# A change to a kernel

A Trainium2 kernel in raw Bass. Each change is traced through the code before it is run; then its result is given, and at the end why.

## The inputs

From the reference program:

~~~python
D_MODEL = 1024
BATCH = 1
SEQ = 256
DEPTH = 1
HEAD_DIM = 64
QBLOCK = 128
EPS = 1e-5
SWA_HEADS = 8
SWA_KV_HEADS = 2
SWA_WINDOW = 128
DIFF_HEADS = 4
NSA_HEADS = 8
NSA_KV_HEADS = 2
CMP_BLOCK = 32
CMP_STRIDE = 16
CMP_HIDDEN = 256
SEL_BLOCK = 64
SEL_TOPN = 16
SEL_QCHUNK = 32
NSA_WINDOW = 512
BRANCH_WIDTH = 512
N_BRANCHES = 3
N_EXPERTS = 32
TOP_K = 4
D_EXPERT = D_MODEL
SWIGLU_LIMIT = 7.0
SWIGLU_ALPHA = 1.702
MOE_BLOCK = 128
A_Q = SWA_HEADS * HEAD_DIM
A_KV = SWA_KV_HEADS * HEAD_DIM
B_QK = DIFF_HEADS * 2 * HEAD_DIM
B_V = DIFF_HEADS * 2 * HEAD_DIM
C_Q = NSA_HEADS * HEAD_DIM
C_KV = NSA_KV_HEADS * HEAD_DIM
NSA_GATES = NSA_HEADS * 3
MERGE_GATES = N_BRANCHES * D_MODEL
IN_SPLITS = (A_Q, A_KV, A_KV, B_QK, B_QK, B_V, C_Q, C_KV, C_KV, C_KV, C_KV, C_KV, C_KV, NSA_GATES, MERGE_GATES)
IN_WIDTH = sum(IN_SPLITS)
DEPTH_2 = 2
GRID_W = 64
CTX_LEN = 256
N_MOD = 9
D_FF = 2816
NA_HEADS = 8
NA_HEAD_DIM = 64
NA_WIDTH = NA_HEADS * NA_HEAD_DIM
NA_KH = 8
NA_KW = 16
def setup_inputs(seed=0):
    out = dict(first_inputs(seed))
    for name, value in second_inputs(seed + 1).items():
        if name != "x":
            out[name + "_2"] = value
    return out
def setup_inputs(seed=0):
    import zlib
    import numpy as np
    out = dict(_drawn_inputs(seed))
    spreads = {}
    factors = {'b_in': 3.574,
     'sinks': 7.095,
     'diff_lambda': 5.343,
     'cmp_pos': 5.94,
     'cmp_b1': 8.0,
     'cmp_b2': 8.0,
     'router_b': 3.652,
     'exp_b1': 8.0,
     'exp_b2': 8.0,
     'mod_b_2': 3.183,
     'norm_g_2': 3.962,
     'na_rpb_2': 8.0,
     'final_g_2': 2.865}
    for name, (base, spread) in spreads.items():
        noise = np.random.default_rng([zlib.crc32(name.encode()), seed]).standard_normal(out[name].shape)
        drawn = base * np.exp(spread * noise) if base else spread * noise
        out[name] = jnp.asarray(drawn.astype(out[name].dtype))
    for name, factor in factors.items():
        out[name] = (out[name] * factor).astype(out[name].dtype)
    return out
~~~

## The kernel

This version passes the check below. Parts that the changes do not touch are left out, as marked.

~~~python
from contextlib import ExitStack
import numpy as np
import concourse.bass as bass
from concourse import mybir
ALU = mybir.AluOpType
ACT = mybir.ActivationFunctionType
F32 = mybir.dt.float32
F32R = mybir.dt.float32r
BF16 = mybir.dt.bfloat16
I32 = mybir.dt.int32
AX_X = mybir.AxisListType.X
P = 128
D = 1024
T = 256
DC = D // P
TB = T // P
# ... lines 17 to 20 left out
NCMP = (T - 32) // 16 + 1
# ... lines 22 to 25 left out
N_MOD = 9
GRID_W, ROWS = 64, T // 64
# ... lines 28 to 39 left out
CONV_ORDER = (1, 2, 0)
CAP = 64
# ... lines 42 to 57 left out
CONSTS = [("ident", P), ("ones", P), ("before", P), ("iota", P), ("col_mask", GRID_W),
# ... lines 59 to 65 left out
ATT = [(kind, blk, g) for kind in ("swa", "slc", "win", "diff") for blk in range(TB) for g in range(2)]
NA_STEPS = [(blk, pair) for blk in range(TB) for pair in range(4)]
# ... lines 68 to 75 stand in the diff
MOE_UNITS = ("gate0", "up0", "gate0_turn", "gate1", "up0_turn", "up1", "gate1_turn", "up1_turn", "down0",
             "gather0", "down1", "gather1", "result", "resultb")
MOE_PLACES = (0, 1, 2, 3, 2, 1, 0, 2, 3, 1, 1, 0, 3, 2)
MU = {name: n for n, name in enumerate(MOE_UNITS)}
# ... lines 80 to 86 left out
NEXT_SLOTS = tuple(range(TURN_SLOTS, TURN_SLOTS + HIGHS))
MOE_RELEASE = [("units", MU[("gate0", "up0", "gate1", "up1", "down0", "down1")[j // 4]] + 1) if j % 4 == 3
               else ("slots", j // 4 * 3 + j % 4 + 1) for j in range(TURN_SLOTS)]
# ... lines 90 to 95 left out
class Plan:
    def __init__(self):
        self.units, self.n_units = {}, 0
        self.slots, self.stream = {}, []
# ... lines 100 to 102 left out
        self.place, self.landing, self.before = [], [], []
        self.since_mods = 0
        self.holder, self.times, self.places = {}, {}, RING1
        self.split_at, self.split_no = [], {}
# ... lines 107 to 116 left out
    def unit(self, name, n=1):
        self.units[name] = self.n_units
        self.n_units += n
    def load(self, name, sources):
        self.slots[name] = len(self.stream)
        self.stream += sources
    def gemm(self, name, tensor, index, k_chunks, col0, cols, n_units, mods_every=0, mods_end=0, split=False):
        self.unit(name, n_units)
        self.slots[name] = []
        before = self.n_mod_slots
# ... lines 127 to 146 left out
        self.slots[name] = len(self.stream)
        self.released[len(self.stream)] = ("units", self.n_units)
        self.stream.append(("w_in", 0, 0, DC, z * P, 2 * P))
    def mod_slots(self, n):
        for _ in range(n):
            block_, layer, g, _ = MODS[self.n_mod_slots // 4]
# ... lines 153 to 157 left out
def make_plan():
# ... lines 159 to 223 left out
    for e, (f, _) in enumerate(FFNS):
# ... lines 225 to 227 left out
        for ab in range(2):
# ... lines 229 to 251 left out
        if e == 3:
            p.unit("norm9")
            for n in CONV_ORDER:
                p.gemm(f"conv{n}", "conv_w_in", 0, DC, n * D, D, 2, split=True)
            p.gemm("conv_out", "conv_w_out", 0, DC, 0, D, 2)
# ... lines 257 to 259 left out
def mod_buffers():
    at, holder, buffers, earlier = 0, [None] * MOD_SUMS, [], []
    for n, (_, _, _, conds) in enumerate(MODS):
        mine = [(at + c) % MOD_SUMS for c in range(conds)]
        buffers.append(mine)
        earlier.append([holder[b] for b in mine])
        for b in mine:
            holder[b] = n
# ... lines 268 to 288 stand in the diff
    def done(self, ins):
        ins.then_inc(self.sem, 1)
# ... lines 291 to 293 left out
    def link(self, ins):
        self.done(ins)
        self.settle()
    def enter(self, turn, per_turn):
        self.turn, self.per_turn, self.first = turn, per_turn, self.n
    def leave(self, turns):
        assert self.n - self.first == self.per_turn, (self.n - self.first, self.per_turn)
        self.n, self.turn = self.first + turns * self.per_turn, None
def build(nc, ins, out):
    with ExitStack() as ctx:
# ... lines 304 to 306 left out
        def sem(name):
            if name not in sems:
                sems[name] = ctx.enter_context(nc.semaphore(name))
            return sems[name]
# ... lines 311 to 316 left out
        xT = sb("xT", [P, DC, T])
# ... lines 318 to 322 left out
        mod1 = sb("mod1", [P, 6, DC])
        mod2 = sb("mod2", [P, 2, N_MOD, DC, 2])
        mod_sums = sb("mod_sums", [P, MOD_SUMS, D])
# ... lines 326 to 331 left out
        psum = ctx.enter_context(nc.psum_tensor("psum", [P, 4, 1024], F32))
# ... lines 333 to 339 left out
        ident, ones, before = const("ident"), const("ones"), const("before")
# ... lines 341 to 363 left out
        cT = area(0, DC, T)
# ... lines 365 to 403 left out
        h_low = sb_at("h_low", [P, DC, T], F32R, hT_at)
        h_high = sb_at("h_high", [P, DC, T], F32R, arena_at + 4 * 2048)
# ... lines 406 to 412 left out
        def unit(u):
            return psum[:, u % 4, :]
# ... lines 415 to 422 left out
        def await_freed(eng, u, turn=None, per_turn=0, free=None):
            n = u // 4 + 1
            eng.wait_ge((free or psum_free)[u % 4], n if turn is None else turn * (per_turn // 4) + n)
        def await_slot(pe, s):
            pe.wait_ge(landed[PLAN.place[s]], 16 * PLAN.landing[s])
        def await_release(eng, s):
            kind, n = PLAN.released[s]
            eng.wait_ge({"slots": slots_used, "units": psum_full, "mods": sem("mod_slots_used")}[kind], n)
# ... lines 431 to 465 left out
            def unit(self, name):
                return psum[:, self.place(name), :]
            def await_unit(self, eng, name):
                eng.wait_ge(self.full, self.full_base + (self.number(name) + 1))
            def await_freed(self, eng, name):
                eng.wait_ge(self.free[self.place(name)], self.free_base[self.place(name)] + (self.use(name) + 1))
# ... lines 472 to 499 left out
        def load_pair(sp, c, before_turn=None, slots=range(TURN_SLOTS)):
            for j, at in enumerate(slots):
# ... lines 502 to 504 left out
                else:
                    c.await_used(sp, j - RING2)
                src = ins[name][c.experts[e]][half * (DC // 2) + k // 2].rearrange("p (k n) -> p k n", k=2)
                place = PLAN.place[PLAN.moe_slot + j]
                sp.dma_start(slot_ap(PLAN.moe_slot + j), src).then_inc((landed_x if c.x else landed)[place], 16)
# ... lines 510 to 526 left out
        def _(sp):
            def stream(s0, s1):
                for s in range(s0, s1):
                    if PLAN.before[s] is not None:
                        await_release(sp, PLAN.before[s])
                    entry = PLAN.stream[s]
                    sp.dma_start(slot_ap(s, entry[3], entry[5]), source(entry)).then_inc(landed[PLAN.place[s]], 16)
            sp.dma_start(xT[:, :, :], ins["xT"].rearrange("(k p) t -> p k t", p=P)).then_inc(sem("x_landed"), 16)
            stream(0, PLAN.moe_slot)
            def before_first(j):
                if PLAN.before[PLAN.moe_slot + j] is not None:
                    await_release(sp, PLAN.before[PLAN.moe_slot + j])
            load_pair(sp, first_turn(0), before_first)
            with sp.Fori(1, PAIRS) as i:
                load_pair(sp, first_turn(i))
            load_pair(sp, over_turn(busiest_expert(sp)), None, OVER_AT)
            with sp.If(many(sp) > CAP):
                sp.wait_ge(psum_full, PLAN.after_moe)
# ... lines 545 to 556 stand in the diff
            mask = const("col_mask")[:, None, :].broadcast_to([P, TB * 8 * ROWS, GRID_W])
            view = area(15360, TB * 8 * ROWS, GRID_W)
            pool.tensor_tensor(view, view, mask, ALU.add).then_inc(sem("rpb_masked"), 1)
            pool.wait_ge(sem("x_ready"), 7)
# ... lines 561 to 563 left out
        def _(act):
# ... lines 565 to 568 left out
            act.activation(cs2[:, :, :], vec("cond2").rearrange("p (k s) -> p k s", s=2), ACT.Silu).then_inc(
                sem("cond_ready"), 1)
# ... lines 571 to 583 stand in the diff
                await_freed(act, U[f"norm{n}"])
                act.activation(rstd[:, 1, :], rstd[:, 0, :], ACT.Sqrt).then_inc(sem("root_ready"), 1)
            act.wait_ge(sem("x_landed"), 16)
            norm(0, xT[:, :, :], hT[:, :, :])
# ... lines 588 to 598 left out
            def piece(name, z, dst):
                u = U[name]
                await_unit(act, u)
                for j in range(2):
                    last = act.activation(dst[:, j, :], unit(u)[:, j * T:(j + 1) * T], ACT.Identity,
                                          bias=vec("b_in")[:, z + j:z + j + 1])
# ... lines 605 to 628 left out
            def exps(s):
# ... lines 630 to 633 left out
                for j in range(4):
                    src = unit(u)[:, j * T:j * T + kw]
                    last = act.activation(probs[:, s % 2, j * T:j * T + kw], src, ACT.Exp,
                                          bias=stats[:, 1, s, j:j + 1], accum_out=stats[:, 2, s, j:j + 1])
# ... lines 638 to 654 left out
            for b in range(3):
                await_freed(act, U[f"mpiece{4 * b + 3}"])
                some = gm[:, b * DC:(b + 1) * DC, :]
                act.activation(some, some, ACT.Sigmoid).then_inc(sem("merge_gates"), 1)
# ... lines 659 to 666 left out
            act.wait_ge(sem("x_ready"), 1)
            act.dma_start(cT, ins["ctxT"].rearrange("(k p) t -> p k t", p=P)).then_inc(sem("ctx_landed"), 16)
            act.dma_start(b2_rows[0:N_EXPERTS, :], ins["exp_b2"]).then_inc(sem("b2_landed"), 16)
            for k in range(DC):
                if k % 2 == 0:
                    act.wait_ge(sem("h1_whole"), k // 2 + 1)
# ... lines 673 to 680 left out
            for b in range(TB):
                act.wait_ge(sem("top_ready"), b + 1)
                act.activation(route[:, 128 + 32 * b:160 + 32 * b], route[:, 36 * b:36 * b + 32], ACT.Exp,
                               bias=route[:, 88 + b:89 + b]).then_inc(sem("route_exp"), 1)
# ... lines 685 to 695 left out
            def high(c, *slots):
                for j in slots:
                    c.await_used(act, j - HIGHS)
                    c.await_slot(act, j)
                    act.activation(high_ap(j, D), slot_ap(PLAN.moe_slot + j), ACT.Copy).then_inc(
                        sem("expert_high_ready" + c.x), 1)
            def experts(c, last=False, over=False):
# ... lines 703 to 710 left out
                def swish(e):
                    act.wait_ge(sem("gate_clamped" + c.x), c.turn * 2 + (e + 1))
                    act.activation(moe_buf("glu"), moe_buf("gate"), ACT.Silu, scale=ALPHA).then_inc(
# ... lines 714 to 765 left out
            for part in range(4):
                two = slice(2 * part, 2 * part + 2)
                if part % 2 == 0:
                    over_turn().await_freed(act, "result" + "b" * (part // 2))
                act.activation(hT[:, two, :], xT[:, two, :], ACT.Square).then_inc(sem("squares_ready"), 1)
            highs = [0]
            def high_parts(until):
                while highs[0] < len(PLAN.split_at) and PLAN.split_at[highs[0]] < until:
                    m = highs[0]
                    s = PLAN.split_at[m]
                    cols = PLAN.stream[s][5]
# ... lines 777 to 781 left out
                    act.activation(high_ap(m, cols), slot_ap(s, 2, cols), ACT.Copy).then_inc(sem("w_high_ready"), 1)
# ... lines 783 to 785 left out
            act.activation(rstd[:, 1, :], rstd[:, 0, :], ACT.Sqrt).then_inc(sem("root_ready"), 1)
# ... lines 787 to 799 stand in the diff
                    high_parts(ahead_of(name, HIGHS - 1))
                    for half in range(2):
# ... lines 802 to 808 left out
                for n, (c0, nc_) in enumerate(FFN_PASSES):
                    name = f"ffn{e}_b{n}"
# ... lines 811 to 821 left out
            act.wait_ge(sem("x_ready"), 2)
# ... lines 823 to 836 left out
            def projected(name, *parts, most=HIGHS):
                high_parts(ahead_of(name, min(most, HIGHS - 1)))
                for half, (dst, scale) in enumerate(parts):
                    u = U[name] + half
                    await_unit(act, u)
                    act.activation(dst, unit(u).rearrange("p (c t) -> p c t", c=4), ACT.Copy, scale=scale).then_inc(
# ... lines 843 to 845 left out
            act.wait_ge(sem("x_ready"), 4)
# ... lines 847 to 858 left out
            def na_exps(s):
# ... lines 860 to 863 left out
                for j in range(2):
                    last = act.activation(na_probs[:, j, :], unit(u)[:, 512 * j:512 * j + 512], ACT.Exp,
                                          bias=stats[:, 1, s, j:j + 1], accum_out=stats[:, 2, s, j:j + 1])
# ... lines 867 to 899 left out
        def _(pe):
            def gemm(name, k_chunks, n_chunks, operands, parts_ready=None, halves_last=False):
                slots, u0 = PLAN.slots[name], U[name]
                n_units = sum(-(-n // 4) for _, _, n in operands)
                for u in range(n_units):
                    open_unit(pe, u0 + u)
                (rhs, c0, n), = operands
                def products(k, js):
                    w = slot_ap(slots[k // 2], 2, n_chunks * P)
                    for j in js:
                        mm = pe.matmul(unit(u0 + j // 4)[:, (j % 4) * T:(j % 4 + 1) * T],
                                       w[:, k % 2, (c0 + j) * P:(c0 + j + 1) * P], rhs(k),
                                       start=(k == 0 and j % 2 == 0), stop=(k == k_chunks - 1),
                                       skip_group_check=True)
                        if k == k_chunks - 1 and (j % 4 == 3 or j == n - 1):
# ... lines 915 to 920 stand in the diff
                            parts_ready(k)
                        await_slot(pe, slots[k // 2])
                together = k_chunks - 4 if halves_last else k_chunks
# ... lines 924 to 977 stand in the diff
                pe.wait_ge(sem("mod_partials"), n + 1)
                open_unit(pe, u)
                for c in range(conds):
                    for j in range(DC):
                        at = j * conds + c
                        mm = pe.matmul(unit(u)[:, at:at + 1], mod_sums[:, MOD_BUFFERS[n][c], j * P:(j + 1) * P],
                                       ones[:, 0:1], start=True, stop=True)
# ... lines 985 to 988 left out
            def norm(n, squares, before_last=None):
                u = U[f"norm{n}"]
                open_unit(pe, u)
# ... lines 992 to 1002 stand in the diff
                return hT[:, k, :]
# ... lines 1004 to 1012 left out
            for n, (c0, nc_) in enumerate(Z_PASSES):
# ... lines 1014 to 1036 left out
            for m in range(2):
                for half in range(2):
                    await_slot(pe, PLAN.slots["cmp_w1"] + 2 * m + half)
# ... lines 1040 to 1183 left out
            pe.matmul(unit(u)[:, 2 * E:3 * E], ones, mask[:, E:2 * E], start=False, stop=True).then_inc(psum_full, 1)
# ... lines 1185 to 1200 left out
            for name in PLAN.pads:
                open_unit(pe, U[name])
                pe.matmul(unit(U[name])[:, 0:E], before, mask[:, 0:E], start=True, stop=True).then_inc(psum_full, 1)
# ... lines 1204 to 1221 left out
            def experts(c, last=False, over=False):
# ... lines 1223 to 1256 left out
                def result(e, final):
                    c.await_freed(pe, f"gate{e}_turn")
# ... lines 1259 to 1321 left out
            def results_added():
                pe.wait_ge(sem("x_ready"), 2)
                pe.sem_inc(psum_full, U["norm2"] - PLAN.after_moe)
            norm(2, hT, results_added)
# ... lines 1326 to 1343 stand in the diff
                open_unit(pe, u)
                for j in range(2):
                    rows = slice(64 * j, 64 * j + 64)
# ... lines 1347 to 1351 left out
            await_freed(pe, U["even_ctx"])
            na_scores(0)
            await_freed(pe, U["even_vu"])
            await_freed(pe, U["even_ctx"] + 1)
# ... lines 1356 to 1413 left out
            gemm("even_out", DC, DC, [(lambda k: cat[:, k, :], 0, DC)], halves_last=True)
            for e in (2, 3):
                norm(5 + e, hT)
# ... lines 1417 to 1424 stand in the diff
            ffn(4, 10)
            norm(11, hT)
        @block.vector
        def _(dve):
# ... lines 1429 to 1436 left out
            def finish(ins_, u, done):
                free(ins_, u)
                await_freed(dve, u)
                dve.sem_inc(sem(done), 1)
            dve.wait_ge(sem("vecs_landed"), 16)
            dve.wait_ge(sem("cond_ready"), 2)
            def mod_slot(i):
                n, pair = divmod(i, 4)
                block_, layer, g, conds = MODS[n]
# ... lines 1446 to 1452 left out
                for k in (2 * pair, 2 * pair + 1):
                    for c in range(conds):
                        part = mod_sums[:, MOD_BUFFERS[n][c], :]
# ... lines 1456 to 1468 left out
            def modulation(n):
                block_, layer, g, conds = MODS[n]
# ... lines 1471 to 1484 left out
                if g % 3 == 1:
                    await_freed(dve, u)
                    at = (layer * 3 + g // 3) * DC
# ... lines 1488 to 1492 left out
            def root(n, eps):
                u = U[f"norm{n}"]
                await_unit(dve, u)
                free(dve.tensor_scalar(rstd[:, 0, :], unit(u)[:, 0:T], 1.0 / D, eps, ALU.mult, ALU.add), u)
                dve.wait_ge(sem("root_ready"), n + 1)
                link(dve.reciprocal(rstd[:, 0, :], rstd[:, 1, :]))
            def norm(n, src, dst, scale, shift, eps):
                root(n, eps)
# ... lines 1501 to 1522 stand in the diff
            for i in range(4):
                mod_slot(i)
            root(0, EPS1)
            link(dve.tensor_tensor(hT[:, :, :], xT[:, :, :], rstd[:, 0:1, :].broadcast_to([P, DC, T]), ALU.mult))
# ... lines 1527 to 1534 left out
            for k in range(DC):
                last = dve.tensor_scalar(hT[:, k, :], hT[:, k, :], mod1[:, 1, k:k + 1], mod1[:, 0, k:k + 1], ALU.mult,
# ... lines 1537 to 1555 left out
            for m, z in enumerate((Z_KCM, Z_VCM)):
                dst = blocks[:, m, :].rearrange("p (j c) -> p j c", j=16)
                for g in range(2):
                    for odd in range(2):
                        for late in range(2):
                            src = zT[64 * g:64 * g + 64, z, 16 * late:16 * late + 16 * NCMP]
                            src = src.rearrange("p (c x) -> p x c", x=16)[:, odd::2, :]
# ... lines 1563 to 1578 left out
            for b in range(TB):
                cb = const("cmp_bias")[:, None, 16 * b:16 * b + NCMP].broadcast_to([P, 4, NCMP])
                for g in range(2):
                    src = unit(u)[:, 512 * g + 64 * b:512 * g + 64 * b + 64]
                    src = src.rearrange("p (h c) -> p h c", h=4)[:, :, 0:NCMP]
# ... lines 1584 to 1629 left out
            def attended(s):
# ... lines 1631 to 1633 left out
                if kind == "swa":
                    dve.wait_ge(sem("sink_exp"), [a[0] for a in ATT[:s + 1]].count("swa"))
# ... lines 1636 to 1647 left out
                dst = o_nat[:, blk, branch, at:at + 4 * dv]
# ... lines 1649 to 1687 left out
            for br in range(3):
                mods_of(f"branch{br}")
                for half in range(2):
                    u = U[f"branch{br}"] + half
                    gate = gm[:, br * DC + 4 * half:br * DC + 4 * half + 4, :]
                    dst = merged[:, 4 * half:4 * half + 4, :]
                    dve.wait_ge(sem("merge_gates"), br + 1)
                    await_unit(dve, u)
                    if br == 0:
                        free(dve.tensor_tensor(dst, chunks(u), gate, ALU.mult), u)
                        await_freed(dve, u)
                    else:
                        free(dve.tensor_tensor(merge_tmp, chunks(u), gate, ALU.mult), u)
                        await_freed(dve, u)
                        last = dve.tensor_tensor(dst, dst, merge_tmp, ALU.add)
                        if (br, half) == (2, 1):
# ... lines 1704 to 1723 stand in the diff
            total, expd, replaced = small[:, 92:94], small[:, 128:192], small[:, 192:264]
            mask, gate, place = small[:, 264:328], small[:, 328:392], small[:, 392:456]
# ... lines 1726 to 1784 left out
            def select(pair_of, x, done):
                slots = slot_no[:, None, :].broadcast_to([P, 2, CAP])
# ... lines 1787 to 1809 left out
            def low(c, *slots):
                for j in slots:
                    dve.wait_ge(sem("expert_high_ready" + c.x), c.turn * TURN_SLOTS + (j + 1))
                    dve.tensor_tensor(low_ap(PLAN.moe_slot + j, D), slot_ap(PLAN.moe_slot + j),
                                      high_ap(j, D).bitcast(F32), ALU.subtract).then_inc(
# ... lines 1815 to 1820 left out
            def experts(c, steps, last=False, over=False):
                gb, ub, glu = moe_buf("gate", DC), moe_buf("up", DC), moe_buf("glu", DC)
                b1 = VEC_AT["exp_b1"][0]
                def biased(dst, name, e, chunk):
                    bias = vecs[:, bass.ds(c.experts[e] * (2 * DC) + (b1 + chunk), DC)]
# ... lines 1826 to 1842 left out
                def add_result():
                    for half in range(2):
                        name = "result" + "b" * half
                        c.await_unit(dve, name)
                        dst = acc[:, 4 * half:4 * half + 4, :]
# ... lines 1848 to 1873 left out
                low(c, 19)
                select(lambda at: small[:, bass.ds(c.columns + (at + 2), 2)], c.x, steps.link)
                up_half(1)
                low(c, 20, 21, 22, 23)
                if not last:
                    low(c, *NEXT_SLOTS)
                add_result()
            low(first_turn(0), 0, 1, 2, 3)
            most = many(dve)
            with dve.Fori(0, PAIRS) as i:
                steps.enter(i, 7)
                experts(first_turn(i), steps)
# ... lines 1886 to 1894 stand in the diff
                    dve.sem_inc(free_x[q], 1)
                steps_x = Steps(dve, sem("dve_steps_x"))
# ... lines 1897 to 1921 left out
            dve.sem_inc(sem("x_ready"), 1)
            lows, mods_done, at = [0], [4 * L1_MODS], [moe_end]
            def low_parts(until):
                for s in range(at[0], until):
                    if s in PLAN.split_no:
                        m, cols = PLAN.split_no[s], PLAN.stream[s][5]
                        dve.wait_ge(sem("w_high_ready"), m + 1)
                        dve.tensor_tensor(low_ap(s, cols), slot_ap(s, 2, cols), high_ap(m, cols).bitcast(F32),
                                          ALU.subtract).then_inc(sem("w_split"), 1)
# ... lines 1931 to 1951 left out
            def ffn(e, layer, which, between=None):
# ... lines 1953 to 1956 left out
                for n, (c0, nc_) in enumerate(FFN_PASSES):
                    low_parts(ahead_of(f"ffn{e}_b{n}", HIGHS - 1))
                    for half in range(2):
                        k = min(4, nc_ - 4 * half)
                        u = U[f"ffn{e}_b{n}"] + half
                        dst = hm[:, c0 + 4 * half:c0 + 4 * half + k, :]
                        await_freed(dve, U[f"ffn{e}_a{n}"] + half)
                        await_unit(dve, u)
                        free(dve.tensor_tensor(dst, chunks(u, k), dst, ALU.mult), u)
                    low_parts(ahead_of(f"ffn{e}_b{n}"))
                    for half in range(2):
# ... lines 1968 to 1970 left out
                        dve.tensor_tensor(m_low[:, c:c + k, :], hm[:, c:c + k, :],
                                          m_high[:, c:c + k, :].bitcast(F32), ALU.subtract).then_inc(
                            sem("ffn_hidden"), 1)
                    modulations_of(f"ffn{e}_b{n}")
# ... lines 1975 to 1981 stand in the diff
            link(dve.reciprocal(small[:, 0:T], small[:, T:2 * T]))
            for k in range(DC):
                last = dve.scalar_tensor_tensor(xT[:, k, :], xT[:, k, :], vec("final1")[:, k:k + 1], small[:, 0:T],
                                                ALU.mult, ALU.mult)
            link(last)
            ffn(0, 0, 0, lambda: norm2(4, 0, 0, 1))
# ... lines 1988 to 1995 stand in the diff
            low_parts(ahead_of("even_vu"))
            for part in range(H_PARTS):
                low_part(6, part, ctx_scaled, mod2[:, 0, 3, :, 1])
            low_parts(ahead_of("even_ctx", 0))
# ... lines 2000 to 2017 left out
            for s in range(len(NA_STEPS)):
# ... lines 2019 to 2024 left out
                await_unit(dve, u)
# ... lines 2026 to 2032 stand in the diff
            ffn(3, 1, 0)
# ... lines 2034 to 2056 left out
            for part in range(DC // 2):
                u = U["conv0"] + part // 2
                y = conv_y[:, 2 * part:2 * part + 2, :]
                if part % 2 == 0:
                    await_unit(dve, u)
                b = unit(u)[:, 512 * (part % 2):512 * (part % 2) + 512].rearrange("p (c t) -> p c t", c=2)
                last = dve.tensor_tensor(y, b, y, ALU.mult)
                last.then_inc(sem("conv_ready"), 1)
                if part % 2 == 1:
# ... lines 2066 to 2072 stand in the diff
def shape_constants():
    q = np.arange(P)
    c = {}
    c["ident"] = np.eye(P, dtype=np.float32)
    c["ones"] = np.ones((P, P), np.float32)
    c["before"] = (q[:, None] < q[None, :]).astype(np.float32)
# ... lines 2079 to 2103 left out
def kernel(**inputs):
# ... lines 2105 to 2108 left out
    def cols(v):
        v = v.reshape(-1, P)
        return np.ascontiguousarray(v.T)
    def slots(w):
# ... lines 2113 to 2144 left out
    first = GRID_W - 1 - np.arange(GRID_W)
# ... lines 2146 to 2160 left out
    for name, v in arrays.items():
        arrays[name] = v = np.ascontiguousarray(v)
        ins[name] = nc.dram_tensor(f"in_{name}", v.shape, mybir.dt.from_np(v.dtype), kind="ExternalInput").ap()
# ... lines 2164 to 2167 left out
~~~

## The check

Each version is built for the chip and then run in the instruction-level simulator with its race detector on. The run must end, and the outputs must be finite and agree with the reference within bounds. A version can fail by a data race, a semaphore race, a deadlock, NaN or inf, wrong values, a read of memory that it has not written, or a refusal by the build. The simulator fills memory that was never written with NaN and refuses most reads of bytes that still belong to an earlier tile.

## Change 1, to the kernel above

~~~diff
--- before.py
+++ after.py
@@ -68,8 +68,8 @@
 MODS = [(1, 0, g, 1) for g in range(6)] + [(2, layer, g, 2 if (layer, g) < (0, 5) else 1)
                                            for layer in range(2) for g in range(N_MOD)]
 MOD_SUMS = 3
-ATT_MOD_SLOTS = [16 * s // len(ATT) for s in range(len(ATT) + 1)]
-L1_MODS = 6 + 6
+ATT_MOD_SLOTS = [4 * s // len(ATT) for s in range(len(ATT) + 1)]
+L1_MODS = 6 + 3
 PIECE_STEPS = [s for s in range(len(ATT)) if s % 4 != 3]
 MOE_SLOTS = [("exp_w1", e, k, half) for e in range(2) for half in range(2) for k in range(0, DC, 2)] + \
             [("exp_w2", e, k, 0) for e in range(2) for k in range(0, DC, 2)]
@@ -268,21 +268,30 @@
         at += conds
     return buffers, earlier
 MOD_BUFFERS, MOD_BUFFER_BEFORE = mod_buffers()
+GAIN2_BUFFER = [b for b in range(MOD_SUMS) if b not in MOD_BUFFERS[L1_MODS]][0]
 PLAN = make_plan()
 U = PLAN.units
 N_NORMS = 12
 NORM_AFTER = {1: "w_out", 5: "ffn0_out", 7: "even_out", 8: "ffn2_out", 9: "ffn3_out", 10: "conv_out",
               11: "ffn4_out"}
+ADD_SIGNALS = (1, 5, 6)
 ADDS = ["w_out", "ffn0_out", "ffn1_out", "even_out", "ffn2_out", "ffn3_out", "conv_out", "ffn4_out"]
 NORM_SHIFT = {4: (0, 0, 1), 5: (0, 1, 0), 6: (0, 1, 1), 7: (0, 2, 0), 8: (1, 0, 0), 9: (1, 1, 0), 10: (1, 2, 0),
               3: (0, 0, 0)}
-H_PARTS = 4
+PAIRS_OF = tuple((k, k + 1) for k in range(0, DC, 2))
+SINGLES_FIRST = ((0,), (1,)) + PAIRS_OF[1:]
+SINGLES_LAST = PAIRS_OF[:-1] + ((DC - 2,), (DC - 1,))
+H_PARTS = len(SINGLES_FIRST)
 BOUNDARY = 2
 BEFORE_NORM = set(NORM_AFTER.values()) | {"ffn1_out"}
-def in_parts(n):
-    return n in NORM_AFTER or n == 2
+def square_parts(n):
+    if n in NORM_AFTER:
+        return SINGLES_LAST
+    if n == 2:
+        return PAIRS_OF
+    return () if n == 3 else (tuple(range(DC)),)
 def squares_before(n):
-    return sum(4 if in_parts(m) else m != 3 for m in range(n))
+    return sum(len(square_parts(m)) for m in range(n))
 class Steps:
     def __init__(self, eng, sem):
         self.eng, self.sem, self.n, self.per_turn, self.turn, self.first = eng, sem, 0, 0, None, 0
@@ -545,12 +554,12 @@
                 rounds_loop(sp, None, lambda c, last=False: load_pair(sp, c))
                 sp.wait_ge(full_x, TURN_UNITS + ROUND_UNITS * (ROUNDS - 1))
             stream(moe_end, len(PLAN.stream))
-            for part in range(H_PARTS):
+            for part in range(len(PAIRS_OF)):
                 two = slice(2 * part, 2 * part + 2)
                 sp.wait_ge(sem("y_parts"), part + 1)
                 sp.dma_start(out.rearrange("(k p) t -> p k t", p=P)[:, two, :], hT[:, two, :]).then_inc(
                     sem("stored"), 16)
-            sp.wait_ge(sem("stored"), 16 * H_PARTS)
+            sp.wait_ge(sem("stored"), 16 * len(PAIRS_OF))
         @block.gpsimd
         def _(pool):
             pool.wait_ge(sem("rpb_landed"), 16 * ROWS)
@@ -571,13 +580,14 @@
             def norm(n, src, squares):
                 if n in NORM_AFTER:
                     name = NORM_AFTER[n]
-                    for part in range(4):
-                        two = slice(2 * part, 2 * part + 2)
-                        if part % 2 == 0:
-                            act.wait_ge(sem("x_chunks"), 2 * ADDS.index(name) + part // 2 + 1)
+                    for part in SINGLES_LAST:
+                        some = slice(part[0], part[-1] + 1)
+                        if part[-1] in ADD_SIGNALS:
+                            act.wait_ge(sem("x_chunks"),
+                                        len(ADD_SIGNALS) * ADDS.index(name) + ADD_SIGNALS.index(part[-1]) + 1)
                         else:
-                            await_freed(act, U[name] + part // 2)
-                        act.activation(squares[:, two, :], src[:, two, :], ACT.Square).then_inc(
+                            await_freed(act, U[name] + part[-1] // 4)
+                        act.activation(squares[:, some, :], src[:, some, :], ACT.Square).then_inc(
                             sem("squares_ready"), 1)
                 else:
                     act.activation(squares, src, ACT.Square).then_inc(sem("squares_ready"), 1)
@@ -787,13 +797,12 @@
             act.activation(small[:, T:2 * T], small[:, 0:T], ACT.Sqrt).then_inc(sem("root_ready"), 1)
             def split_h(n, whole=hT):
                 layer, which, t = NORM_SHIFT[n]
-                for k in range(DC):
-                    if k % 2 == 0:
-                        act.wait_ge(sem("h_whole"), H_PARTS * (n - 3) + k // 2 + 1)
-                    last = act.activation(h_high[:, k, :], whole[:, k, :], ACT.Identity,
-                                          bias=mod2[:, layer, 3 * which, k, t:t + 1])
-                    if k % 2 == 1:
-                        last.then_inc(sem("h_high_ready"), 1)
+                for part, some in enumerate(SINGLES_FIRST):
+                    act.wait_ge(sem("h_whole"), H_PARTS * (n - 3) + part + 1)
+                    for k in some:
+                        last = act.activation(h_high[:, k, :], whole[:, k, :], ACT.Identity,
+                                              bias=mod2[:, layer, 3 * which, k, t:t + 1])
+                    last.then_inc(sem("h_high_ready"), 1)
             def ffn(e, before_out=None):
                 for n, (c0, nc_) in enumerate(FFN_PASSES):
                     name = f"ffn{e}_a{n}"
@@ -915,6 +924,7 @@
                             mm.then_inc(psum_full, 1)
                     if k % 2 == 1 and k != k_chunks - 1 and js[-1] == n - 1:
                         mm.then_inc(slots_used, 1)
+                    return mm
                 def await_parts(k):
                     if k % 2 == 0:
                         if parts_ready:
@@ -924,54 +934,84 @@
                 for k in range(together):
                     await_parts(k)
                     products(k, range(n))
-                for half in range(2):
-                    for k in range(together, k_chunks):
-                        if half == 0:
-                            await_parts(k)
-                        products(k, range(4 * half, 4 * half + 4))
-            def split_gemm(name, k_chunks, n_chunks, high, low, parts_ready=None, halves_last=False, between=None):
+                for k in range(together, k_chunks):
+                    await_parts(k)
+                    products(k, range(4))
+                if halves_last:
+                    for j in range(4, n):
+                        for k in range(together, k_chunks):
+                            mm = products(k, (j,))
+                        if j == 5:
+                            mm.then_inc(sem("columns_done"), 1)
+            def split_gemm(name, k_chunks, n_chunks, high, low, parts_ready=None, halves_last=False, between=None,
+                           high_ready=None):
                 slots, u0 = PLAN.slots[name], U[name]
-                def products(k, half):
+                def products(k, js, high_first=None):
                     s = slots[k // 2]
                     wh, wl = high_ap(PLAN.split_no[s], n_chunks * P), low_ap(s, n_chunks * P)
-                    for j in range(4 * half, min(4 * half + 4, n_chunks)):
-                        dst = unit(u0 + half)[:, (j % 4) * T:(j % 4 + 1) * T]
-                        cols = slice(j * P, (j + 1) * P)
-                        first, last = k == 0 and j % 2 == 0, k == k_chunks - 1
-                        pe.matmul(dst, wh[:, k % 2, cols], high[:, k, :], start=first, stop=False,
-                                  skip_group_check=True)
-                        pe.matmul(dst, wh[:, k % 2, cols], low[:, k, :], start=False, stop=False,
-                                  skip_group_check=True)
-                        mm = pe.matmul(dst, wl[:, k % 2, cols], high[:, k, :], start=False, stop=last,
-                                       skip_group_check=True)
-                    if last:
+                    def product(j, w, h, first=False, stop=False):
+                        return pe.matmul(unit(u0 + j // 4)[:, (j % 4) * T:(j % 4 + 1) * T],
+                                         w[:, k % 2, j * P:(j + 1) * P], h[:, k, :], start=first, stop=stop,
+                                         skip_group_check=True)
+                    last = k == k_chunks - 1
+                    if high_first:
+                        for j in js:
+                            product(j, wh, high, first=k == 0 and j % 2 == 0)
+                            product(j, wl, high)
+                        high_first()
+                        for j in js:
+                            mm = product(j, wh, low)
+                    else:
+                        for j in js:
+                            product(j, wh, high, first=k == 0 and j % 2 == 0)
+                            product(j, wh, low)
+                            mm = product(j, wl, high, stop=last)
+                    if last and js[-1] in (3, n_chunks - 1):
                         mm.then_inc(psum_full, 1)
-                    if half == 1 and k % 2 == 1 and not last:
+                    elif js[-1] == n_chunks - 1 and k % 2 == 1:
                         mm.then_inc(slots_used, 1)
+                    return mm
                 def await_parts(k):
                     if k % 2 == 0:
                         pe.wait_ge(sem("w_split"), PLAN.split_no[slots[k // 2]] + 1)
-                        if parts_ready:
-                            parts_ready(k)
-                await_parts(0)
+                    if parts_ready:
+                        parts_ready(k)
+                halves = range(4), range(4, n_chunks)
                 for half in range(2):
                     open_unit(pe, u0 + half)
                     for k in range(2):
-                        products(k, half)
+                        if half == 0 and k == 0 and high_ready:
+                            pe.wait_ge(sem("w_split"), PLAN.split_no[slots[0]] + 1)
+                            high_ready()
+                            products(0, halves[0], lambda: parts_ready(0))
+                            continue
+                        if half == 0:
+                            await_parts(k)
+                        products(k, halves[half])
                 if between:
                     between()
                 together = k_chunks - 4 if halves_last else k_chunks
                 for k in range(2, together):
                     await_parts(k)
                     for half in range(2):
-                        products(k, half)
-                for half in range(2):
-                    for k in range(together, k_chunks):
-                        if half == 0:
-                            await_parts(k)
-                        products(k, half)
+                        products(k, halves[half])
+                for k in range(together, k_chunks):
+                    await_parts(k)
+                    products(k, halves[0])
+                if halves_last:
+                    for j in halves[1]:
+                        for k in range(together, k_chunks):
+                            mm = products(k, (j,))
+                        if name in ADDS and j == 5:
+                            mm.then_inc(sem("columns_done"), 1)
             def after_norm(n):
-                return lambda k: pe.wait_ge(sem("h_parts"), H_PARTS * (n - 3) + k // 2 + 1)
+                def parts_ready(k):
+                    for part, some in enumerate(SINGLES_FIRST):
+                        if some[0] == k:
+                            pe.wait_ge(sem("h_parts"), H_PARTS * (n - 3) + part + 1)
+                return parts_ready
+            def first_high(n):
+                return lambda: pe.wait_ge(sem("h_high_ready"), H_PARTS * (n - 3) + 1)
             def mod_sum(n):
                 conds = MODS[n][3]
                 u = U[mod_unit(n)]
@@ -992,11 +1032,12 @@
                 for k in range(DC):
                     if k == DC - 1 and before_last:
                         before_last()
-                    if k % 2 == 0 and (k == 0 or in_parts(n)):
-                        pe.wait_ge(sem("squares_ready"), squares_before(n) + k // 2 + 1)
+                    for part, some in enumerate(square_parts(n)):
+                        if some[0] == k:
+                            pe.wait_ge(sem("squares_ready"), squares_before(n) + part + 1)
                     mm = pe.matmul(unit(u)[:, 0:T], ones, squares[:, k, :], start=(k == 0), stop=(k == DC - 1))
                     if n == 2:
-                        mm = pe.matmul(unit(u)[:, 512:512 + T], mod_sums[:, 0, k * P:(k + 1) * P], squares[:, k, :],
+                        mm = pe.matmul(unit(u)[:, 512:512 + T], mod_sums[:, GAIN2_BUFFER, k * P:(k + 1) * P], squares[:, k, :],
                                        start=(k == 0), stop=(k == DC - 1))
                 mm.then_inc(psum_full, 1)
             def h_rhs(k):
@@ -1326,18 +1367,20 @@
             def ffn(e, normed, norm_between=None):
                 for ab in range(2):
                     for n, (c0, nc_) in enumerate(FFN_PASSES):
+                        first = (ab, n) == (0, 0)
                         split_gemm(f"ffn{e}_{'ab'[ab]}{n}", DC, nc_, h_high, h_low,
-                                   after_norm(normed) if (ab, n) == (0, 0) else None)
+                                   after_norm(normed) if first else None,
+                                   high_ready=first_high(normed) if first else None)
                         mod_sums_of(f"ffn{e}_{'ab'[ab]}{n}")
                 split_gemm(f"ffn{e}_out", FC, DC, m_high, m_low,
-                           lambda k: pe.wait_ge(sem("ffn_hidden"), 6 * e + k // 4 + 1), halves_last=True,
+                           lambda k: k % 4 or pe.wait_ge(sem("ffn_hidden"), 6 * e + k // 4 + 1), halves_last=True,
                            between=(lambda: norm(norm_between, hT)) if norm_between is not None else None)
                 mod_sums_of(f"ffn{e}_out")
             ffn(0, 3, 4)
             ffn(1, 4, 5)
             split_gemm("even_qk", DC, DC, h_high, h_low, after_norm(5))
             split_gemm("even_vu", DC, DC, h_high, h_low, between=lambda: norm(6, ctx_scaled))
-            split_gemm("even_ctx", DC, DC, h_high, h_low, after_norm(6))
+            split_gemm("even_ctx", DC, DC, h_high, h_low, after_norm(6), high_ready=first_high(6))
             def na_scores(s):
                 blk, pair = NA_STEPS[s]
                 u = U[f"na_scores{s}"]
@@ -1417,8 +1460,9 @@
                 ffn(e, 5 + e)
             norm(9, hT)
             for n in CONV_ORDER:
-                split_gemm(f"conv{n}", DC, DC, h_high, h_low, after_norm(9) if n == CONV_ORDER[0] else None,
-                           halves_last=n == CONV_ORDER[-1])
+                first = n == CONV_ORDER[0]
+                split_gemm(f"conv{n}", DC, DC, h_high, h_low, after_norm(9) if first else None,
+                           halves_last=n == CONV_ORDER[-1], high_ready=first_high(9) if first else None)
             gemm("conv_out", DC, DC, [(lambda k: conv_y[:, k, :], 0, DC)],
                  lambda k: pe.wait_ge(sem("conv_ready"), k // 2 + 1), halves_last=True)
             norm(10, hT)
@@ -1501,22 +1545,22 @@
                 parts(n, src, dst, scale, shift)
             def low_part(n, part, whole, shift):
                 dve.wait_ge(sem("h_high_ready"), H_PARTS * (n - 3) + part + 1)
-                for k in (2 * part, 2 * part + 1):
+                for k in SINGLES_FIRST[part]:
                     last = dve.scalar_tensor_tensor(h_low[:, k, :], whole[:, k, :], shift[:, k:k + 1],
                                                     h_high[:, k, :].bitcast(F32), ALU.add, ALU.subtract)
                 last.then_inc(sem("h_parts"), 1)
             def parts(n, src, dst, scale, shift):
-                def scaled(part):
-                    for k in (2 * part, 2 * part + 1):
+                def scaled(some):
+                    for k in some:
                         last = dve.scalar_tensor_tensor(dst[:, k, :], src[:, k, :], scale[:, k:k + 1], rstd[:, 0, :],
                                                         ALU.mult, ALU.mult)
                     return last
                 if n in (1, N_NORMS - 1):
-                    for part in range(H_PARTS):
-                        scaled(part).then_inc(sem("h1_whole" if n == 1 else "y_parts"), 1)
+                    for some in PAIRS_OF:
+                        scaled(some).then_inc(sem("h1_whole" if n == 1 else "y_parts"), 1)
                     return
-                for part in range(H_PARTS):
-                    scaled(part).then_inc(sem("h_whole"), 1)
+                for part, some in enumerate(SINGLES_FIRST):
+                    scaled(some).then_inc(sem("h_whole"), 1)
                     if part:
                         low_part(n, part - 1, dst, shift)
                 low_part(n, H_PARTS - 1, dst, shift)
@@ -1704,20 +1748,23 @@
                             last.then_inc(sem("merged_ready"), 1)
                         else:
                             link(last)
-            def add_to(dst, u0, gate):
+            def add_to(dst, name, gate):
+                u0, before = U[name], ADDS.index(name)
                 for k in range(DC):
                     u = u0 + k // 4
-                    if k % 4 == 0:
+                    if k in (0, DC - 2):
                         await_unit(dve, u)
+                    elif k == 4:
+                        dve.wait_ge(sem("columns_done"), before + 1)
                     last = dve.scalar_tensor_tensor(dst[:, k, :], unit(u)[:, (k % 4) * T:(k % 4 + 1) * T],
                                                     gate[:, k:k + 1], dst[:, k, :], ALU.mult, ALU.add)
                     if k == 3:
                         free(last, u)
-                    elif k % 4 == 1:
+                    elif k in ADD_SIGNALS:
                         last.then_inc(sem("x_chunks"), 1)
                 return last, u
             mods_of("w_out")
-            finish(*add_to(xT, U["w_out"], mod1[:, 2, :]), "x_ready")
+            finish(*add_to(xT, "w_out", mod1[:, 2, :]), "x_ready")
             norm(1, xT[:, :, :], hT[:, :, :], mod1[:, 4, :], mod1[:, 3, :], EPS1)
             E = N_EXPERTS
             vals, top, negmax = small[:, 0:72], small[:, 72:88], small[:, 88:90]
@@ -1886,9 +1933,9 @@
                 steps.leave(PAIRS)
             for k in range(DC):
                 gain = vec("final1")[:, k:k + 1]
-                last = dve.tensor_scalar(mod_sums[:, 0, k * P:(k + 1) * P], ones, gain, gain, ALU.mult, ALU.mult)
+                last = dve.tensor_scalar(mod_sums[:, GAIN2_BUFFER, k * P:(k + 1) * P], ones, gain, gain, ALU.mult, ALU.mult)
             link(last)
-            link(dve.tensor_scalar(mod_sums[:, 0, :], mod_sums[:, 0, :], 1.0 / D, None, ALU.mult))
+            link(dve.tensor_scalar(mod_sums[:, GAIN2_BUFFER, :], mod_sums[:, GAIN2_BUFFER, :], 1.0 / D, None, ALU.mult))
             experts(over_turn(busiest_expert(dve)), steps, over=True)
             with dve.If(most > CAP):
                 for q in range(4):
@@ -1975,7 +2022,7 @@
                 if between:
                     between()
                 low_parts(ahead_of(f"ffn{e}_out"))
-                finish(*add_to((xT, cT)[t], U[f"ffn{e}_out"], mod2[:, layer, 3 * which + 2, :, t]), "x_ready")
+                finish(*add_to((xT, cT)[t], f"ffn{e}_out", mod2[:, layer, 3 * which + 2, :, t]), "x_ready")
                 modulations_of(f"ffn{e}_out")
             parts(3, xT, hT, gain3, mod2[:, 0, 0, :, 0])
             dve.wait_ge(sem("root_ready"), 4)
@@ -1988,8 +2035,8 @@
             ffn(1, 0, 0, lambda: norm2(5, 0, 1))
             low_parts(ahead_of("even_qk"))
             root(6, EPS2)
-            for part in range(H_PARTS):
-                for k in (2 * part, 2 * part + 1):
+            for some in SINGLES_FIRST:
+                for k in some:
                     last = dve.scalar_tensor_tensor(ctx_scaled[:, k, :], cT[:, k, :], mod2[:, 0, 4, k:k + 1, 1],
                                                     rstd[:, 0, :], ALU.mult, ALU.mult)
                 last.then_inc(sem("h_whole"), 1)
@@ -2026,7 +2073,7 @@
                 free(dve.tensor_tensor(na_o[:, blk, P * pair:P * pair + P].rearrange("p (h d) -> p h d", h=2),
                                        chunks(u, 2, HD), wide(stats[:, 2, s, 0:2], HD), ALU.mult), u)
             low_parts(ahead_of("even_ctx"))
-            finish(*add_to(xT, U["even_out"], mod2[:, 0, 5, :, 0]), "x_ready")
+            finish(*add_to(xT, "even_out", mod2[:, 0, 5, :, 0]), "x_ready")
             norm2(7, 0, 2)
             ffn(2, 0, 2)
             norm2(8, 1, 0)
@@ -2066,7 +2113,7 @@
                     dve.wait_ge(sem("conv_ready"), part + 1)
                     dve.sem_inc(psum_free[u % 4], 1)
             low_parts(ahead_of("conv0", BOUNDARY))
-            finish(*add_to(xT, U["conv_out"], mod2[:, 1, 5, :, 0]), "x_ready")
+            finish(*add_to(xT, "conv_out", mod2[:, 1, 5, :, 0]), "x_ready")
             norm2(10, 1, 2)
             ffn(4, 1, 2)
             norm(11, xT[:, :, :], hT[:, :, :], vec("final2"), None, EPS2)
~~~

### Trace

1. Hunks in order.
 - `ATT_MOD_SLOTS` 16→4 and `L1_MODS` 12→9: which modulations run in layer 1.
 - New constants: `GAIN2_BUFFER`, `ADD_SIGNALS`, `SINGLES_FIRST/LAST`, `H_PARTS` 4→5, `square_parts`.
 - SP store loop: `y_parts`, `stored`.
 - ACT `norm`: squares in five parts; `x_chunks`, `squares_ready`.
 - ACT `split_h`: `h_whole`, `h_high_ready`.
 - PE `gemm` and `split_gemm`: column-wise tail, new semaphore `columns_done`, early start on `h_high`.
 - PE `after_norm`, `first_high`, `norm`: waits per part.
 - PE callers: `ffn`, `even_ctx`, `conv`.
 - DVE `low_part`, `parts`, `add_to`, gain matrix in `mod_sums`, ctx scaling.

2. Part counts. `PAIRS_OF` = (0,1),(2,3),(4,5),(6,7). `SINGLES_FIRST` = (0),(1),(2,3),(4,5),(6,7), so `H_PARTS` is 5. `SINGLES_LAST` = (0,1),(2,3),(4,5),(6),(7). The stores and norms 1 and 11 use `PAIRS_OF`: DVE raises `y_parts` four times, SP waits 1..4, then `stored` at 64. The printed ACT loop waits `h1_whole` at `k // 2 + 1`, up to 4, which matches the four raises.

3. `squares_ready`. Norm 0 raises 1, norm 1 raises 5, norm 2 raises 4 (the printed `for part in range(4)` loop), norm 3 none, norm 4 one, norm 5 five. `squares_before(2)` = 1+5 = 6, so PE waits 7, 8, 9, 10 at k = 0, 2, 4, 6; ACT reaches 10. For norm 5, `squares_before(5)` = 1+5+4+0+1 = 11, and PE waits 12..16 at k = 0, 2, 4, 6, 7. The counts agree.

4. `x_chunks`. `add_to` signals at k = 1, 5, 6; k = 3 goes to `free(last, u)` and k = 7 to `finish`. ACT waits, for `w_out` (index 0): part (0,1) at 1, (2,3) through `await_freed` of unit 0, (4,5) at 2, (6) at 3, (7) through `await_freed` of unit 1. For `ffn0_out` (index 1) the waits are 4, 5, 6. `ffn1_out` also goes through `add_to`, so its three signals keep the index right for `even_out` (10, 11, 12). VectorE is a FIFO, so the signal at 5 also covers 4.

5. `columns_done`: can DVE read PSUM that PE still writes? At k = 4 DVE waits `columns_done` >= index+1. PE runs j = 4 over the last four k, then j = 5, and `if j == 5: mm.then_inc(...)` sits on the final-k matmul of j = 5. Matmuls complete in program order, as the Trainium skill's TensorE page states, so j = 4 is done too. PE then writes j = 6 and 7. A unit is 1024 fp32, two banks; j = 4, 5 take columns 0–511 and j = 6, 7 take 512–1023. DVE reads the unit's first bank and PE writes its second. The skill's PSUM page puts a collision within one bank and quadrant only. At k = 6 DVE calls `await_unit`. There is no conflict.

6. Do waits and raises of `columns_done` pair up? PE order is w_out, ffn0_out, ffn1_out, even_out, ffn2_out, ffn3_out, conv_out, ffn4_out, equal to `ADDS`. `split_gemm` guards by `name in ADDS`, so conv0 with `halves_last` raises nothing. `gemm` has no guard: `even_out` and `conv_out` pass `halves_last=True`. The `w_out` call is left out; the raise depends on that argument.

7. Semaphore increments in the new tails. In `gemm`, `psum_full` still comes at j = 3 and j = 7 of the last k, and `slots_used` when `js[-1] == n - 1`, for odd k before the last; the single-column loop reaches this only at j = 7. In `split_gemm` the last k raises `psum_full` for js ending in 3 or `n_chunks - 1`, otherwise `slots_used` at the last column with odd k. For j = 4, 5, 6 neither fires, so j = 5 carries only `columns_done`. With a 6-column pass the second half ends at 5 = `n_chunks - 1`, and no tail is used. Each slot is released after its last reader.

8. Start flags in the `high_first` path. At k = 0, j = 0 has start and clears its bank, j = 1 finds bits clear and overwrites, j = 2 opens the second bank, j = 3 follows. `wl` times `high` then adds, and `wh` times `low` adds after `parts_ready(0)`. Nothing restarts a bank in between, since all later products have `first=False` for that half. `mm` is assigned in the last loop, and k = 0 increments nothing.

9. Does the early start read unready data? `w_split` is awaited for slot 0 first, which covers high and low weights. `first_high(n)` waits `h_high_ready` at 5(n-3)+1; ACT raises it after k = 0. `h_low` of k = 0 waits `h_parts` 5(n-3)+1. At k = 1, `await_parts(1)` now calls `parts_ready` for odd k as well and meets part (1,) at +2; k = 2 at +3, k = 4 at +4, k = 6 at +5. For norm 3: 1..5. For norm 6: 16..20. The second half needs no wait, since half 0 went first.

10. `ffn_hidden`: `k % 4 or pe.wait_ge(...)` waits at k = 0, 4, …, 20 for 6e+1 … 6e+6. Four chunks per signal over 22 chunks gives six signals, so the skipped wait at k = 2 was a repeat. `conv_out` uses `gemm`, where `parts_ready` is still called at even k only.

11. Can the finer norm parts deadlock? DVE does scaled(0), scaled(1), low 0, scaled(2), low 1, …, and low p waits only for `h_high` part p, whose `h_whole` came two signals earlier. For norm 6 DVE raises all five `h_whole`, then runs five `low_part`. PE adds only waits that precede its `h_parts` wait in the same chain. No cycle appears.

12. `GAIN2_BUFFER`. Buffers by mod: 0:[0], 1:[1], 2:[2], 3:[0], 4:[1], 5:[2], 6:[0,1], 7:[2,0], 8:[1,2], 9:[0,1], 10:[2,0]. `MOD_BUFFERS[9]` = [0,1] gives buffer 2. All three uses (one on PE, two statements on DVE) were renamed. The previous reader of buffer 2 is `mod_sum(8)`, whose result DVE must collect within layer 1. Mod 9 leaves buffer 2 alone; mod 10 overwrites it, and the printed `mods_done` starts at 4*9, with `parts(3, …)` needing the norm 2 root before `ffn(0)`. The exact places of `mod_slot(36..)` are in left-out lines.

13. The shift of three mods. 12 fewer attention slots equal 3 mods of 4 slots, consistent with 12→9. Mods 9 and 10 (layer 0, g = 3, 4) are now first needed at `norm2(5, 0, 1)` inside `ffn(1)`, and mod 11 at the `even_out` gate. Norm 3, norm 4 and the ffn0/ffn1 gates need mods 6, 7, 8, which stay in layer 1. The schedule in `make_plan` is left out; nothing printed places mods 9 and 10 too late.

14. Weighing. The riskiest new access is DVE reading columns 4 and 5 while PE still writes the same unit; `dve.wait_ge(sem("columns_done"), before + 1)` and the bank split at column 512 close it. The remaining risk is the unseen mod schedule and the `w_out` call. No printed line leads to a failure, so the forecast is that the version passes.

Verdict before the run: it passes the check (chance of passing: 77 in 100).

### Result

The version passed the check. It also gave the right result on a Trainium2 chip.

## Why change 1 passed

A near version failed with a data race:

~~~text
PsumBankConflict: PSUM bank conflict (core 0): DVE READ(psum) and the earlier PE WRITE(psum) both use PSUM bank 4, partitions 0-31, and nothing orders them: the earlier instruction is PE instruction #7354 and engine DVE is only synchronized with PE instructions through #7342.
Prior Instruction I-7977 :  PE Matmult out=[dt.float32@psum_set+2304:[[4096, 128], [1, 256]]] in=[dt.float32r@m_high_60_set+5376:[[5632, 128], [1, 256]], dt.float32r@w_low_55_set+16000:[[16384, 128], [1, 128]]] start_tensor_calc=False stop_tensor_calc=True tile_size=(128, 128) tile_position=(0, 0)  update:S[columns_done]++1
[cut]
~~~

From that version to this one:

~~~diff
--- before.py
+++ after.py
@@ -276,5 +276,4 @@
               11: "ffn4_out"}
 ADD_SIGNALS = (1, 5, 6)
-COLUMN_SIGNALS = (4, 5, 6)
 ADDS = ["w_out", "ffn0_out", "ffn1_out", "even_out", "ffn2_out", "ffn3_out", "conv_out", "ffn4_out"]
 NORM_SHIFT = {4: (0, 0, 1), 5: (0, 1, 0), 6: (0, 1, 1), 7: (0, 2, 0), 8: (1, 0, 0), 9: (1, 1, 0), 10: (1, 2, 0),
@@ -943,5 +942,5 @@
                         for k in range(together, k_chunks):
                             mm = products(k, (j,))
-                        if j in COLUMN_SIGNALS:
+                        if j == 5:
                             mm.then_inc(sem("columns_done"), 1)
             def split_gemm(name, k_chunks, n_chunks, high, low, parts_ready=None, halves_last=False, between=None,
@@ -1004,5 +1003,5 @@
                         for k in range(together, k_chunks):
                             mm = products(k, (j,))
-                        if name in ADDS and j in COLUMN_SIGNALS:
+                        if name in ADDS and j == 5:
                             mm.then_inc(sem("columns_done"), 1)
             def after_norm(n):
@@ -1754,8 +1753,8 @@
                 for k in range(DC):
                     u = u0 + k // 4
-                    if k in (0, DC - 1):
+                    if k in (0, DC - 2):
                         await_unit(dve, u)
-                    elif k in COLUMN_SIGNALS:
-                        dve.wait_ge(sem("columns_done"), len(COLUMN_SIGNALS) * before + COLUMN_SIGNALS.index(k) + 1)
+                    elif k == 4:
+                        dve.wait_ge(sem("columns_done"), before + 1)
                     last = dve.scalar_tensor_tensor(dst[:, k, :], unit(u)[:, (k % 4) * T:(k % 4 + 1) * T],
                                                     gate[:, k:k + 1], dst[:, k, :], ALU.mult, ALU.add)
~~~

The place most easily broken is `add_to`, where DVE reads columns 4 and 5 of a unit that PE is still filling. PE runs j = 4, 5, 6, 7 in turn over the last four k, and `if j == 5: mm.then_inc(sem("columns_done"), 1)` is the only early signal. The unit's first bank holds j = 4 and 5; its second holds 6 and 7. After `dve.wait_ge(sem("columns_done"), before + 1)` at k = 4, DVE reads a bank that PE has finished; `if k in (0, DC - 2): await_unit(dve, u)` guards the second.

The near version signalled after each of 4, 5 and 6. Its message shows this: PE wrote at `psum_set+2304`, which is 4 × 512 + 256, so bank 4, column j = 5, with `stop_tensor_calc=True` and the `columns_done` update. DVE was synchronized only through #7342, which is 12 matmuls before #7354: four k times three products, the end of j = 4. The DVE read is likely column 4, in the same bank. The near lines for column 6 had the same flaw against j = 7.

The deciding rule is that two engines may not use one PSUM bank and quadrant unordered, whatever the addresses. The message reports it, and the Trainium skill's PSUM page states it.

The trace in hindsight. Step 5 decided it: the signal after j = 5 is a whole-bank boundary, which the near version's message confirms. Step 11 has one false clause, "whose h_whole came two signals earlier". By the code, `low_part(n, part - 1, dst, shift)` follows `scaled(some)` of the next part, so for parts 0 to 3 one signal lies after their own, and for part 4 none does. The absence of a cycle does not depend on it. Steps 6, 12 and 13 leaned on left-out lines: the `w_out` call of `gemm`, the places of `mod_slot(36..)` and the schedule in `make_plan`. The pass settles those doubts for this version. The counts for `squares_ready`, `x_chunks`, `h_parts`, `ffn_hidden` and `MOD_BUFFERS` hold on recount.

To carry over. When a reader on another engine is let into a PSUM unit before the whole unit is written, check that each early signal falls where a 2 KiB bank is finished, not merely where a column is.
